# A change to a kernel

A Trainium2 kernel in raw Bass. Each change is traced through the code before it is run; then its result is given, and at the end why.

## The inputs

From the reference program:

~~~python
D_MODEL = 1024
BATCH = 1
SEQ = 1024
DEPTH = 1
DEC_BATCH = 8
DEC_SEQ = 1
PAST_LEN = 256
PAGE_SIZE = 128
N_HEADS = 8
HEAD_DIM = 64
ATT_WIDTH = N_HEADS * HEAD_DIM
IDX_HEADS = 4
IDX_DIM = 64
TOPK_MAX = 256
Q_BLOCK = 128
N_BUCKETS = 32
MAX_DISTANCE = 128
SSM_WIDTH = 512
GROUP = 16
N_GROUPS = SSM_WIDTH // GROUP
STATE_DIM = 64
DT_MIN = 0.001
DT_MAX = 0.1
D_FF = 4 * D_MODEL
CONV_W = 3
EPS = 1e-6
SPLITS = (ATT_WIDTH, ATT_WIDTH, ATT_WIDTH, IDX_HEADS * IDX_DIM, IDX_DIM, IDX_HEADS, SSM_WIDTH, D_MODEL, D_MODEL)
IN_WIDTH = sum(SPLITS)
kernel_name = "dsa_s5_gated_hybrid_step"
~~~

The reference program's inputs, by name, type and shape:

~~~text
x_prompt: float32 [1, 1024, 1024]
x_sample: float32 [8, 1, 1024]
cache_k: float32 [1, 20, 128, 8, 64]
cache_v: float32 [1, 20, 128, 8, 64]
cache_kidx: float32 [1, 20, 128, 64]
state_ssm_re: float32 [1, 8, 32, 64]
state_ssm_im: float32 [1, 8, 32, 64]
state_conv: float32 [1, 8, 2, 8192]
page_table: int32 [8, 2]
rel_bias: float32 [32, 8]
w_in: float32 [1, 1024, 4420]
g_pre_mix: float32 [1, 1024]
g_post_mix: float32 [1, 1024]
lam_re: float32 [1, 32, 64]
lam_im: float32 [1, 32, 64]
log_dt: float32 [1, 32]
b_re: float32 [1, 32, 64, 16]
b_im: float32 [1, 32, 64, 16]
c_re: float32 [1, 32, 16, 64]
c_im: float32 [1, 32, 16, 64]
d_skip: float32 [1, 512]
w_glu: float32 [1, 512, 512]
b_glu: float32 [1, 512]
w_att_out: float32 [1, 512, 1024]
w_ssm_out: float32 [1, 512, 1024]
w_o: float32 [1, 1024, 1024]
g_pre_ffn: float32 [1, 1024]
g_post_ffn: float32 [1, 1024]
w_up: float32 [1, 1024, 8192]
conv_w: float32 [1, 3, 8192]
conv_b: float32 [1, 8192]
w_down: float32 [1, 4096, 1024]
~~~

## The kernel

This version passes the check below. Parts that the changes do not touch are left out, as marked.

~~~python
from contextlib import ExitStack
import itertools
import math
import numpy as np
import concourse.bass as bass
from concourse import mybir
ALU = mybir.AluOpType
ACT = mybir.ActivationFunctionType
AX = mybir.AxisListType
F32 = mybir.dt.float32
F32R = mybir.dt.float32r
I32 = mybir.dt.int32
P = 128
D = 1024
KD = D // P
NP = 1024
NS = 8
T = NP + NS
NT = NP // P
TILES = [(i * P, P) for i in range(NT)] + [(NP, NS)]
CH = T // 3
BANK = 512
H, HD = 8, 64
AW = H * HD
JH, ID = 4, 64
# ... lines 26 to 30 left out
SW, GC, NG, ST = 512, 16, 32, 64
# ... lines 32 to 41 left out
    pe.matmul(out, wh, xh, start=first, stop=False)
    pe.matmul(out, wh, xl, start=False, stop=False)
    return pe.matmul(out, wl, xh, start=False, stop=last)
def project(pe, ps, slot, wh, wl, xh, xl, kt, m=P, first=True, last=True):
# ... lines 46 to 51 left out
def thirds(ps, slot, m=P):
# ... lines 53 to 55 left out
def newton_rstd(dve, rstd, std, var, done, base=0):
    dve.reciprocal(rstd[:, :], std[:, :]).then_inc(done, 1)
    dve.wait_ge(done, base + 1)
    dve.tensor_tensor(std[:, :], rstd[:, :], rstd[:, :], ALU.mult).then_inc(done, 1)
    dve.wait_ge(done, base + 2)
    dve.tensor_tensor(std[:, :], std[:, :], var[:, :], ALU.mult).then_inc(done, 1)
    dve.wait_ge(done, base + 3)
    dve.tensor_scalar(std[:, :], std[:, :], -0.5, 1.5, ALU.mult, ALU.add).then_inc(done, 1)
    dve.wait_ge(done, base + 4)
    dve.tensor_tensor(rstd[:, :], rstd[:, :], std[:, :], ALU.mult).then_inc(done, 1)
    dve.wait_ge(done, base + 5)
def phase_norm(nc, g):
    with ExitStack() as ctx:
        sb = lambda n, s, d=F32: ctx.enter_context(nc.sbuf_tensor(n, s, d))
# ... lines 70 to 78 left out
        sem = g.sem
# ... lines 80 to 125 left out
        def _(dve):
# ... lines 127 to 134 left out
            def low_part(i):
                t0, n = TILES[i]
                dve.wait_ge(hi_done, i + 1)
                dve.tensor_tensor(g.hT_l[:, :, t0:t0 + n],
                                  psf[:, (i % 2) * 1024:(i % 2) * 1024 + 1024].rearrange(
                                      "p (k t) -> p k t", k=KD)[:, :, 0:n],
                                  g.hT_h[:, :, t0:t0 + n].bitcast(F32), ALU.subtract).then_inc(lo_done, 1)
# ... lines 142 to 168 left out
class SsmParameters:
    def __init__(self, nc, stack, sem, table):
        sb = lambda n, s, d=F32: stack.enter_context(nc.sbuf_tensor("r_" + n, s, d, side="right"))
        self.sgn, self.swap = sb("sgn", [P, 1]), sb("swap", [P, P])
        self.bb_x, self.bb_s, self.c_x, self.c_s = (
            table[:, 2 * n:2 * n + 2, :].rearrange("p h m -> p (h m)").rearrange("p (g c) -> p g c", c=GC) for n in range(4))
        self.pr, self.pi = sb("pr", [P, NG, L + 1]), sb("pi", [P, NG, L + 1])
        self.qr, self.qi = sb("qr", [P, NG, L]), sb("qi", [P, NG, L])
        self.wr, self.wi = sb("wr", [P, NG]), sb("wi", [P, NG])
        self.rad = sb("rad", [P, NG])
        self.dsk = sb("dsk", [GC, NG])
        self.lr, self.li, self.dt = sb("lr", [P, NG]), sb("li", [P, NG]), sb("dt", [P, NG])
        self.ki = sb("ki", [P, NG], I32)
        (self.par_in, self.bc_in, self.lam_turned, self.lam_copied, self.c_turned, self.c_copied, self.act_par,
         self.dve_par, self.steps, self.setup_done) = (sem("r_" + n) for n in (
             "par_in", "bc_in", "lam_turned", "lam_copied", "c_turned", "c_copied", "act_par", "dve_par", "steps",
             "setup_done"))
# ... lines 186 to 217 left out
        ps = g.ps
# ... lines 219 to 224 left out
        ps = g.ps
# ... lines 226 to 232 left out
        ps, steps = g.ps, [0]
# ... lines 234 to 338 left out
def phase_mix(nc, g):
    GB, NBATCH = 4, NG // 4
    US0 = 32
    with ExitStack() as ctx:
        sb = lambda n, s, d=F32: ctx.enter_context(nc.sbuf_tensor("j_" + n, s, d))
        ps, par = g.ps, g.par
        sem = lambda n: g.sem("j_" + n)
# ... lines 346 to 348 left out
        wst = sb("wst", [P, 2, KD, P])
        wh = sb("wh", [P, 2, KD, P], F32R)
        wl = sb("wl", [P, 2, KD, P], F32R)
# ... lines 352 to 356 left out
        NK = NT - 2
# ... lines 358 to 361 left out
        count, one = sb("count", [P, NK]), sb("one", [P, 1])
# ... lines 363 to 408 left out
        w_in = [sem(f"w_in{i}") for i in range(2)]
        w_hi, w_lo, third_done, evac = (sem(s) for s in ("w_hi", "w_lo", "third_done", "evac"))
# ... lines 411 to 448 left out
        def _(sp):
            def load_w(v):
                col, n, _ = units[v]
                if v >= 2:
                    sp.wait_ge(w_lo, v - 1)
                sp.dma_start(wst[:, v % 2, :, 0:n], wv[:, :, col:col + n]).then_inc(w_in[v % 2], 16)
# ... lines 455 to 457 left out
            def tok_store(n):
                kind, m = units[turned_units[n]][2], n % 4
                cs = slice(m * P, (m + 1) * P)
# ... lines 461 to 469 left out
            def load_u(b):
# ... lines 471 to 476 left out
                cs = slice(b * GB * GC, (b + 1) * GB * GC)
                sp.dma_start(u_tok[:, :, :], g.d_u.rearrange("p (g i) -> p g i", g=NG)[:, b * GB:(b + 1) * GB, :]).then_inc(u_in, 16)
                sp.dma_start(us_tok[:, :], g.d_us[:, cs]).then_inc(u_in, 16)
# ... lines 480 to 494 left out
            for v in range(NU):
# ... lines 496 to 508 left out
                if v == UK + 2:
                    sp.wait_ge(d_out, 16 * H)
                    table = g.d_bias[:, P - 1:P - 1 + P * (DIST - 1)].rearrange("h (p m) -> p h m", m=DIST - 1)
                    for h in range(0, H, 4):
                        sp.dma_start(g.t8[:, h:h + 4, :], table[:, h:h + 4, 0:2 * P]).then_inc(t8_in, 16)
# ... lines 514 to 535 left out
                if v == UK:
                    sp.wait_ge(last_copied, 1)
                    for half, (pd, sd) in enumerate(((g.ssm_re_prompt, g.ssm_re_sample), (g.ssm_im_prompt, g.ssm_im_sample))):
                        cs = slice(half * ST, (half + 1) * ST)
                        sp.dma_start(pd, xlt[:, cs]).then_inc(last_out, 16)
                        sp.dma_start(sd.rearrange("s g p -> (s g) p").rearrange("(t r) p -> r t p", r=P),
                                     x1t[:, :, cs]).then_inc(last_out, 16)
# ... lines 543 to 557 left out
        def _(pool):
# ... lines 559 to 563 left out
            def low(v):
                s, n = v % 2, units[v][1]
                pool.wait_ge(w_hi, v + 1)
                pool.tensor_tensor(wl[:, s, :, 0:n], wst[:, s, :, 0:n], wh[:, s, :, 0:n].bitcast(F32),
                                   ALU.subtract).then_inc(w_lo, 1)
                pool.wait_ge(w_lo, v + 1)
# ... lines 570 to 621 left out
            for v in range(UQ + 1, NU):
# ... lines 623 to 628 left out
                if v == UV + 1:
                    pool.wait_ge(t8_in, 16 * 2)
                    pool.wait_ge(b31_ready, 1)
                    pool.tensor_tensor(g.t8[:, :, :], g.t8[:, :, :], over(g.b31[:, :], 2 * P), ALU.subtract).then_inc(t8_ready, 1)
                    pool.wait_ge(t8_ready, 1)
        @block.scalar
        def _(act):
            def high(v):
                s, n = v % 2, units[v][1]
                act.wait_ge(w_in[s], 16 * (v // 2 + 1))
                if v >= 2:
                    act.wait_ge(third_done, 3 * (v - 1))
                act.activation(wh[:, s, :, 0:n], wst[:, s, :, 0:n], ACT.Copy).then_inc(w_hi, 1)
# ... lines 642 to 668 left out
            def evacuate(v, c):
                _, n, kind = units[v]
                t, cs = 3 * v + c, slice(c * CH, (c + 1) * CH)
# ... lines 672 to 686 left out
                if v == UK + 2 and c == 0:
                    act.wait_ge(d_out, 16 * H)
# ... lines 689 to 796 left out
        def _(dve):
# ... lines 798 to 809 left out
            def count_from(limits, op=ALU.is_ge):
                done = counts[0]
# ... lines 812 to 815 left out
                dve.wait_ge(counted, done + NK)
# ... lines 817 to 848 left out
            def accumulate(s):
                i, c, n, h0 = scores[s]
                sc, own = g.mask[i - 2][:, c:c + n], g.mask[i - 2][:, i * P:(i + 1) * P]
# ... lines 852 to 931 left out
        def _(pe):
            def third(v, c):
                s, n, t = v % 2, units[v][1], 3 * v + c
                if c == 0:
                    pe.wait_ge(w_lo, v + 1)
# ... lines 937 to 1007 left out
            def turn(n):
# ... lines 1009 to 1016 left out
                if kind == "k":
                    pe.wait_ge(d_copied, H)
# ... lines 1019 to 1120 left out
DIST = 383
# ... lines 1122 to 1126 left out
def phase_attention(nc, g):
    with ExitStack() as ctx:
        sb = lambda n, s, d=F32: ctx.enter_context(nc.sbuf_tensor("t_" + n, s, d))
        ps, sem = g.ps, lambda n: g.sem("t_" + n)
# ... lines 1131 to 1172 left out
        def _(sp):
# ... lines 1174 to 1176 left out
            sp.dma_start(g.table[:, :], g.page_table.rearrange("b n -> (b n)").unsqueeze(0)).then_inc(tab_in, 16)
# ... lines 1178 to 1183 left out
            for n, (dst, src) in enumerate((
# ... lines 1185 to 1187 left out
                    (g.gT[:, :, :], g.d_g), (g.w_glu_st[:, :, :], g.w_glu.rearrange("(k p) n -> p k n", p=P)))):
# ... lines 1189 to 1217 left out
        def _(act):
            def probs(n, e):
                k, w = 2 * n + e, (n // 4 + 1) * P
                act.wait_ge(nmx_done, k + 1)
                act.activation(lg[:, k % NLG, 0:w], lg[:, k % NLG, 0:w], ACT.Exp,
# ... lines 1223 to 1234 left out
            def y_high(n):
                i, m = divmod(n, 4)
                act.wait_ge(yn_done, n + 1)
                act.activation(g.ya_h[:, m, i * P:(i + 1) * P], yn[:, n % 2, :], ACT.Copy).then_inc(yh_done, 1)
            for n in range(NPAIR + 4):
# ... lines 1240 to 1250 left out
                if 3 <= n < NPAIR + 3:
                    y_high(n - 3)
        @block.vector
        def _(dve):
# ... lines 1255 to 1285 left out
            def y_low(n):
                i, m = divmod(n, 4)
                dve.wait_ge(yh_done, n + 1)
                o = g.ya_h[:, m, i * P:(i + 1) * P]
                dve.tensor_tensor(g.ya_l[:, m, i * P:(i + 1) * P], yn[:, n % 2, :], o.bitcast(F32),
                                  ALU.subtract).then_inc(yl_done, 1)
            for n in range(NPAIR + 4):
# ... lines 1293 to 1300 left out
                if n >= 4:
                    y_low(n - 4)
# ... lines 1303 to 1365 left out
def phase_late(nc, g):
    BH = NS * H
    NTH = 3 * 4
    with ExitStack() as ctx:
        sb = lambda n, s, d=F32: ctx.enter_context(nc.sbuf_tensor("a_" + n, s, d))
        ps, sem = g.ps, lambda n: g.sem("a_" + n)
        gT, wst = g.gT, g.w_glu_st
        wh, wl = sb("wh", [P, 4, SW], F32R), sb("wl", [P, 4, SW], F32R)
        with ExitStack() as after_gate:
            late_v = after_gate.enter_context(nc.sbuf_tensor("a_late_v", [P, 4, 2, AW], F32))
        xh, xl = sb("xh", [P, 4, T], F32R), sb("xl", [P, 4, T], F32R)
        sg = sb("sg", [P, 2, T])
        kk, prod = sb("k", [P, 2, 2, AW]), sb("prod", [P, 2, AW])
# ... lines 1379 to 1381 left out
        rel_rep = sb("rel_rep", [NB, NS, H])
        bias = sb("bias", [BH, SK])
        wcol, wtmp = sb("wcol", [NS * JH, 1]), sb("wtmp", [NS * JH, NS])
        qm = sb("qm", [ID, NS, NS * JH])
        kxT = sb("kxT", [ID, 2, SK])
        sc32 = sb("sc32", [NS * JH, SK])
        sc = sb("sc", [NS, SK])
        m8 = sb("m8", [NS, 8])
        lgT = sb("lgT", [P, 2, BH])
        self8, self64, selfc = sb("self8", [NS, H]), sb("self64", [BH, H]), sb("selfc", [BH, 1])
        lg, dmsk = sb("lg", [BH, SK]), sb("dmsk", [BH, SK])
        mx, nmx, den, rden = (sb(n, [BH, 1]) for n in ("mx", "nmx", "den", "rden"))
        pself = sb("pself", [BH, NS])
        DIAG = BH + H
        pT = sb("pT", [P, NS * BH + NS * DIAG])
# ... lines 1397 to 1404 stand in the diff
            sem(n) for n in ("w_hi", "w_lo", "x_hi", "x_lo", "third", "sig", "gated", "y_hi", "y_lo"))
        zero, picked, setup, w_done, w_read, kx_turned, kx_copied, sc_done, sc_ready, sum_done, sum_read, sel = (
            sem(n) for n in ("zero", "picked", "setup", "w_done", "w_read", "kx_turned", "kx_copied", "sc_done", "sc_ready",
                             "sum_done", "sum_read", "sel"))
        q_spread, k_used, lgt_ready, lg_done, self_ready, self_done, self_read, msk_done, bias_done, bias_read = (
            sem(n) for n in ("q_spread", "k_used", "lgt_ready", "lg_done", "self_ready", "self_done", "self_read",
                             "msk_done", "bias_done", "bias_read"))
# ... lines 1412 to 1419 stand in the diff
        def _(sp):
            for dst, src in ((qs, g.d_qs), (ks, g.k_sample), (vs, g.v_sample)):
                sp.dma_start(dst[:, :], src).then_inc(row_in, 16)
            for b in range(NS):
                pages = [sp.value_load(g.table[0:1, 2 * b + q:2 * b + q + 1], min_val=0, max_val=g.cache_k.shape[0] - 1)
                         for q in range(2)]
                if b >= 2:
                    sp.wait_ge(k_used, b - 1)
# ... lines 1428 to 1438 stand in the diff
            def y_low(m):
# ... lines 1440 to 1445 stand in the diff
                ks_ = slice(2 * j, 2 * j + 2)
# ... lines 1447 to 1461 stand in the diff
            def index_copy(b):
                act.wait_ge(kx_turned, b + 1)
                if b >= 2:
                    act.wait_ge(sc_done, b - 1)
                act.activation(kxT[:, b % 2, 0:PAST], ps[0:ID, 3 + b % 2, 0:PAST], ACT.Copy)
                act.activation(kxT[:, b % 2, PAST:SK], g.skw[0:ID, b:b + 1], ACT.Copy).then_inc(kx_copied, 1)
            def sigmoid(t):
                m, c = divmod(t, 3)
                act.wait_ge(third, t + 1)
                if m >= 2 and c == 0:
                    act.wait_ge(y_lo, m - 1)
                act.activation(sg[:, m % 2, c * CH:(c + 1) * CH], ps[:, c, 0:CH], ACT.Sigmoid, bias=g.b_l[:, m:m + 1]).then_inc(sig, 1)
# ... lines 1474 to 1490 stand in the diff
            act.wait_ge(zero, 2)
            for q in range(2):
# ... lines 1493 to 1498 stand in the diff
            def step(ins):
                ins.then_inc(dv, 1)
                steps[0] += 1
                dve.wait_ge(dv, steps[0])
            def x_low(k):
                dve.wait_ge(x_hi, k + 1)
                dve.tensor_tensor(xl[:, k, :], gT[:, k, :], xh[:, k, :].bitcast(F32), ALU.subtract).then_inc(x_lo, 1)
            def key_dots(b):
                dve.wait_ge(k_in[b % 2], 32 * (b // 2 + 1))
                dve.wait_ge(q_spread, b + 1)
                if b:
                    dve.wait_ge(lgt_ready, b)
                dve.tensor_tensor(prod[:, :, :], kk[:, b % 2, :, :],
                                  ps[:, q_bank(b), :].unsqueeze(1).broadcast_to([P, 2, AW]), ALU.mult).then_inc(k_used, 1)
                dve.wait_ge(k_used, b + 1)
                dve.tensor_reduce(lgT[:, :, b * H:(b + 1) * H], prod[:, :, :].rearrange("p q (h c) -> p q h c", h=H),
                                  AX.X, ALU.add).then_inc(lgt_ready, 1)
            def gate(m):
                dve.wait_ge(sig, 3 * m + 3)
                dve.tensor_tensor(sg[:, m % 2, :], sg[:, m % 2, :], gT[:, m, :], ALU.mult).then_inc(gated, 1)
# ... lines 1519 to 1523 left out
            qmf = qm[:, :, :].rearrange("p b n -> p (b n)")
            for j in range(JH):
# ... lines 1526 to 1540 stand in the diff
            dve.tensor_copy(sc[:, :], ps[0:NS, 5, 0:SK]).then_inc(sum_read, 1)
# ... lines 1542 to 1559 stand in the diff
            dve.wait_ge(self_read, 1)
            dve.wait_ge(msk_done, 1)
# ... lines 1562 to 1570 stand in the diff
            step(dve.scalar_tensor_tensor(out=lg[:, PAST:SK], in0=selfc[:, :], scalar=0.125, in1=dmsk[:, PAST:SK],
# ... lines 1572 to 1577 stand in the diff
            dve.tensor_scalar(pself[:, :], ownT64[0:BH, :], lg[:, PAST:SK], None, ALU.mult).then_inc(p_ready, 1)
            dve.wait_ge(y_done, 1)
            dve.tensor_tensor(yb[:, :].rearrange("p (h c) -> p h c", h=H), ps[:, 7, :].rearrange("p (h c) -> p h c", h=H),
# ... lines 1581 to 1584 left out
            step(dve.tensor_tensor(g.ya_l[:, :, NP:T], yf[:, :, :], g.ya_h[:, :, NP:T].bitcast(F32), ALU.subtract))
        @block.tensor
        def _(pe):
# ... lines 1588 to 1591 left out
                    mm = pe.transpose(ps[0:ID, 3 + b % 2, q * P:(q + 1) * P], g.kx[:, b, q, :], g.ident[:, :])
                mm.then_inc(kx_turned, 1)
            def spread_q(b):
# ... lines 1595 to 1614 stand in the diff
                mm.then_inc(third, 1)
            pe.wait_ge(setup, 1)
            pe.matmul(ps[0:NS * JH, 6, 0:NS], jsel[ID:ID + JH, :], g.skw[ID:ID + JH, :], start=True, stop=True).then_inc(w_done, 1)
            pe.matmul(ps[0:BH, 5, 0:SK], rel_rep[:, :, :].rearrange("p b h -> p (b h)"), onehot[:, :],
                      start=True, stop=True).then_inc(bias_done, 1)
            index_turn(0)
# ... lines 1621 to 1658 stand in the diff
                mm = pe.transpose(ps[0:BH, 6, q * P:(q + 1) * P], lgT[:, q, :], g.ident[:, :])
            mm.then_inc(lg_done, 1)
            pe.wait_ge(p_ready, 1)
            pe.wait_ge(self_read, 1)
            for q in range(2):
                pe.transpose(ps[:, 4, q * BH:(q + 1) * BH], lg[:, q * P:(q + 1) * P], g.ident[0:BH, 0:BH])
            pe.transpose(ps[0:NS, 4, 2 * BH:3 * BH], pself[:, :], g.ident[0:BH, 0:BH]).then_inc(p_turned, 1)
            pe.wait_ge(p_copied, 1)
            pe.matmul(ps[0:BH, 7, :], psT[:, :], vs[:, :], start=True, stop=False, skip_group_check=True)
            for b in range(NS):
                pe.wait_ge(v_in[b], 32)
                for q in range(2):
                    o = q * NS * BH + b * BH
                    mm = pe.matmul(ps[q * BH:(q + 1) * BH, 7, :], pT[:, o:o + BH], v_page(b, q),
                                   start=(b == 0 and q == 1), stop=(b == NS - 1), skip_group_check=True)
            mm.then_inc(y_done, 1)
            pe.wait_ge(y_own, 1)
            for m in range(4):
                mm = pe.matmul(ps[:, 4, m * NS:(m + 1) * NS], yb[:, m * P:(m + 1) * P], ownT64[:, :], start=True, stop=True)
# ... lines 1678 to 1695 stand in the diff
        conv_in, taps_turned, taps_copied, conv_turned, conv_copied, conv_step, row_out = (
            sem(n) for n in ("conv_in", "taps_turned", "taps_copied", "conv_turned", "conv_copied", "conv_step", "row_out"))
# ... lines 1698 to 1712 stand in the diff
                if m == 1:
                    for j in range(3):
                        sp.dma_start(cst[:, j, :], g.conv_w[j, :].rearrange("(t p) -> t p", p=P)).then_inc(conv_in, 16)
# ... lines 1716 to 1718 left out
            sp.wait_ge(row_out, 16)
        @block.gpsimd
        def _(pool):
# ... lines 1722 to 1736 stand in the diff
                if m == 3:
                    act.wait_ge(taps_turned, 1)
                    act.activation(g.cw[:, :, :].rearrange("p j t -> p (j t)"), ps[:, 6, 0:4 * FT], ACT.Copy).then_inc(taps_copied, 1)
# ... lines 1740 to 1744 left out
        def _(dve):
            def w(j):
                return g.cw[:, j, :].unsqueeze(1).broadcast_to([P, NS, FT])
            def old_rows():
                dve.wait_ge(taps_copied, 1)
                dve.wait_ge(conv_copied, 1)
                dve.tensor_tensor(tmp[:, :, :], sc[:, :, 0, :], w(0), ALU.mult).then_inc(conv_step, 1)
                dve.tensor_tensor(sc[:, :, 1, :], sc[:, :, 1, :], w(1), ALU.mult).then_inc(conv_step, 1)
                dve.wait_ge(conv_step, 2)
# ... lines 1754 to 1759 stand in the diff
                dve.wait_ge(done, 2 * m + 1)
                if m:
                    dve.wait_ge(m_lo, m)
                dve.tensor_tensor(as_thirds(ma[:, :]), thirds(ps, 0), as_thirds(gt[:, s, 0, :]), ALU.mult).then_inc(prod, 1)
                dve.wait_ge(done, 2 * m + 2)
                dve.tensor_tensor(as_thirds(mb[:, :]), thirds(ps, 1), as_thirds(gt[:, s, 1, :]), ALU.mult).then_inc(prod, 1)
                dve.wait_ge(prod, 2 * m + 2)
                dve.tensor_tensor(ma[:, :], ma[:, :], mb[:, :], ALU.add).then_inc(merged, 1)
                dve.wait_ge(m_hi, m + 1)
                dve.tensor_tensor(g.xT_l[:, m, :], ma[:, :], g.xT_h[:, m, :].bitcast(F32), ALU.subtract).then_inc(m_lo, 1)
                if m == 5:
                    old_rows()
        @block.tensor
# ... lines 1773 to 1779 stand in the diff
                    if (m, q) == (2, 1):
                        pe.wait_ge(conv_in, 16 * 5)
# ... lines 1782 to 1789 left out
                    project(pe, ps, q, wh[:, s, 4 * q:4 * q + 4, :], wl[:, s, 4 * q:4 * q + 4, :], xh, xl, 4).then_inc(done, 1)
def phase_out(nc, g):
    with ExitStack() as ctx:
        sb = lambda n, s, d=F32: ctx.enter_context(nc.sbuf_tensor("o_" + n, s, d))
        ps, sem = g.ps, lambda n: g.sem("o_" + n)
        psf = ps[:, :, :].rearrange("p b c -> p (b c)")
        wst = sb("wst", [P, 2, D])
        wh, wl = sb("wh", [P, KD, D], F32R), sb("wl", [P, KD, D], F32R)
# ... lines 1798 to 1805 left out
        w_in = [sem(f"w_in{i}") for i in range(2)]
        x_in = [sem(f"x_in{i}") for i in range(2)]
        w_hi, w_lo, g_in, done, z_done, ss_done, var_done, std_done, r_done, x2_done, xn_done, turned, hi_done, lo_done = (
            sem(n) for n in ("w_hi", "w_lo", "g_in", "done", "z_done", "ss_done", "var_done", "std_done", "r_done",
# ... lines 1810 to 1812 left out
        block = ctx.enter_context(nc.Block())
# ... lines 1814 to 1816 left out
        def _(sp):
            wv = g.w_o.rearrange("(k p) n -> p k n", p=P)
            for k in range(KD):
                if k >= 2:
                    sp.wait_ge(w_lo, k - 1)
                sp.dma_start(wst[:, k % 2, :], wv[:, k, :]).then_inc(w_in[k % 2], 16)
# ... lines 1823 to 1842 left out
        def _(pool):
            for k in range(KD):
                pool.wait_ge(w_hi, k + 1)
                pool.tensor_tensor(wl[:, k, :], wst[:, k % 2, :], wh[:, k, :].bitcast(F32), ALU.subtract).then_inc(w_lo, 1)
# ... lines 1847 to 1849 left out
        def _(act):
            for k in range(KD):
                act.wait_ge(w_in[k % 2], 16 * (k // 2 + 1))
                act.activation(wh[:, k, :], wst[:, k % 2, :], ACT.Copy).then_inc(w_hi, 1)
# ... lines 1854 to 1861 left out
            def high(i):
                t0, n = TILES[i]
                act.wait_ge(turned, i + 1)
                act.activation(g.xT_h[:, :, t0:t0 + n], yb[:, :, 0:n], ACT.Copy).then_inc(hi_done, 1)
            for i in range(9):
                n = rows(i)
                act.wait_ge(done, i + 1)
# ... lines 1869 to 1875 left out
                if i == 8:
                    high(6)
# ... lines 1878 to 1880 left out
                if 2 <= i < 8:
                    high(i - 2)
            high(7)
            high(8)
        @block.vector
        def _(dve):
# ... lines 1887 to 1895 left out
            def low(i):
                t0, n = TILES[i]
                dve.wait_ge(hi_done, i + 1)
                dve.tensor_tensor(g.xT_l[:, :, t0:t0 + n], yb[:, :, 0:n], g.xT_h[:, :, t0:t0 + n].bitcast(F32), ALU.subtract).then_inc(lo_done, 1)
# ... lines 1900 to 1920 left out
        def _(pe):
# ... lines 1922 to 1929 left out
            def products(i, k):
                t0, n = TILES[i]
                for q, (x_, w) in enumerate(((g.xT_h, wh), (g.xT_h, wl), (g.xT_l, wh))):
# ... lines 1933 to 1936 left out
            for k in range(KD):
                pe.wait_ge(w_lo, k + 1)
                for i in range(LEAD):
                    mm = products(i, k)
                    if k == KD - 1:
                        mm.then_inc(done, 1)
            for i in range(LEAD, 9):
# ... lines 1944 to 1946 left out
                mm.then_inc(done, 1)
                for j in {3: (0,), 4: (1,), 5: (2,), 6: (3, 4), 7: (5,), 8: (6, 7, 8)}[i]:
                    turn(j)
class FfnWeights:
    def __init__(self, nc, stack, sem):
        sb = lambda n, d=F32: stack.enter_context(nc.sbuf_tensor("f_" + n, [P, 2, 8 * P], d))
        self.wst, self.wh, self.wl = sb("wst"), sb("wh", F32R), sb("wl", F32R)
        self.w_in = [sem(f"f_w_in{i}") for i in range(2)]
        self.w_hi, self.w_lo = sem("f_w_hi"), sem("f_w_lo")
    def load_first(self, sp, g, j):
        up_v = g.w_up.rearrange("(k p) n -> p k n", p=P)
        sp.dma_start(self.wst[:, j, :].rearrange("p (k n) -> p k n", k=KD),
                     up_v[:, :, j * FF:j * FF + P]).then_inc(self.w_in[j], 16)
    def high_first(self, act, j):
        act.wait_ge(self.w_in[j], 16)
        act.activation(self.wh[:, j, :], self.wst[:, j, :], ACT.Copy).then_inc(self.w_hi, 1)
    def low_first(self, pool, j):
        pool.wait_ge(self.w_hi, j + 1)
        pool.tensor_tensor(self.wl[:, j, :], self.wst[:, j, :], self.wh[:, j, :].bitcast(F32),
                           ALU.subtract).then_inc(self.w_lo, 1)
def phase_ffn(nc, g):
    with ExitStack() as ctx:
        sb = lambda n, s, d=F32: ctx.enter_context(nc.sbuf_tensor("f_" + n, s, d))
        ps, sem = g.ps, lambda n: g.sem("f_" + n)
        wst, wh, wl = g.ffn.wst, g.ffn.wh, g.ffn.wl
# ... lines 1972 to 1987 left out
        w_in, w_hi, w_lo = g.ffn.w_in, g.ffn.w_hi, g.ffn.w_lo
        up_done, up_evac, down_done, down_evac = (sem(n) for n in ("up_done", "up_evac", "down_done", "down_evac"))
        tap0, tap0s, tap1, conv, gelu, prod, g_hi, g_lo, kept_cols, zero = (
            sem(n) for n in ("tap0", "tap0s", "tap1", "conv", "gelu", "prod", "g_hi", "g_lo", "kept_cols", "zero"))
# ... lines 1992 to 2003 left out
        def _(sp):
            def load(j, s, it, q):
                if not isinstance(j, int) or j >= 2:
                    sp.wait_ge(w_lo, j - 1)
                if q < 4:
                    src = up_v[:, :, bass.ds(up_cols(it, q), P)]
                    dst = wst[:, s, :].rearrange("p (k n) -> p k n", k=KD)
                else:
                    src = down_v[:, bass.ds((it - 1) * 2, 2), (q - 4) * BANK:(q - 3) * BANK]
                    dst = wst[:, s, :].rearrange("p (k n) -> p k n", k=2)
                sp.dma_start(dst, src).then_inc(w_in[s], 16)
# ... lines 2015 to 2044 left out
        def _(pool):
            def low(j, s):
                pool.wait_ge(w_hi, j + 1)
                pool.tensor_tensor(wl[:, s, :], wst[:, s, :], wh[:, s, :].bitcast(F32), ALU.subtract).then_inc(w_lo, 1)
# ... lines 2049 to 2069 left out
        def _(act):
            def high(it, q):
                if isinstance(it, int) and it in (0, NG2):
                    s, uses = (q % 2, 16 * (q // 2 + 1)) if it == 0 else (q % 2, 16 * (NJOB // 2))
                else:
                    s, uses = q % 2, it * 48 + 16 * ((q - 2) // 2 + 1)
                act.wait_ge(w_in[s], uses)
                if isinstance(it, int) and it == NG2:
                    act.wait_ge(down_done, (NG2 - 2) * 8 + 4 * (q - 3))
                elif q >= 2:
                    act.wait_ge(up_done, it * 4 + (q - 1))
                elif isinstance(it, int) and it == 1:
                    act.wait_ge(up_done, q + 3)
                elif not isinstance(it, int) or it > 1:
                    act.wait_ge(down_done, it * 8 + (4 * q - 12))
                act.activation(wh[:, s, :], wst[:, s, :], ACT.Copy).then_inc(w_hi, 1)
# ... lines 2086 to 2098 left out
            def gate(it, r, par):
                m = it * 2 + r
                act.wait_ge(conv, m * 2 + 1)
                act.activation(acc[:, 0, :], acc[:, 0, :], ACT.Gelu_apprx_tanh).then_inc(gelu, 1)
            def part(it, r, par):
                m = it * 2 + r
                act.wait_ge(prod, m + 1)
# ... lines 2106 to 2151 left out
        def _(dve):
# ... lines 2153 to 2166 left out
            def product(it, r, par):
# ... lines 2168 to 2170 left out
                dve.tensor_tensor(acc[:, 0, :], acc[:, 0, :], acc[:, 1, :], ALU.mult).then_inc(prod, 1)
            def low(it, r, par):
                m = it * 2 + r
                dve.wait_ge(g_hi, m + 1)
                dve.tensor_tensor(gl[:, par, r, :], acc[:, 0, :], gh[:, par, r, :].bitcast(F32), ALU.subtract).then_inc(g_lo, 1)
# ... lines 2176 to 2234 left out
        def _(pe):
            def ups(it, q, j, s):
                u, r = it * 4 + q, q % 2
                pe.wait_ge(w_lo, j + 1)
# ... lines 2239 to 2242 left out
                w3, l3 = (w[:, s, :].rearrange("p (k n) -> p k n", k=KD) for w in (wh, wl))
                project(pe, ps, r, w3, l3, g.xT_h, g.xT_l, KD).then_inc(up_done, 1)
            def downs(it, j0, par, ups_before=True):
                pe.wait_ge(g_lo, it * 2)
                for m in range(8):
                    if m % 4 == 0:
                        pe.wait_ge(w_lo, j0 + (m // 4 + 1))
# ... lines 2250 to 2253 left out
                    w3, l3 = (w[:, m // 4, :].rearrange("p (k n) -> p k n", k=2)[:, :, (m % 4) * P:(m % 4 + 1) * P]
                              for w in (wh, wl))
# ... lines 2256 to 2287 left out
PER_LAYER = ["cache_k", "cache_v", "cache_kidx", "state_ssm_re", "state_ssm_im", "state_conv", "w_in", "g_pre_mix",
             "g_post_mix", "lam_re", "lam_im", "log_dt", "b_re", "b_im", "c_re", "c_im", "d_skip", "w_glu", "b_glu",
             "w_att_out", "w_ssm_out", "w_o", "g_pre_ffn", "g_post_ffn", "w_up", "conv_w", "conv_b", "w_down"]
class Program:
    def __init__(self, ins, outs):
# ... lines 2293 to 2297 left out
        self.cache_v = ins["cache_v"][0].rearrange("n p h d -> n p (h d)")
# ... lines 2299 to 2302 left out
        self.w_in = ins["w_in"][0]
# ... lines 2304 to 2315 left out
        self.w_att_out = ins["w_att_out"][0]
        self.w_ssm_out = ins["w_ssm_out"][0]
# ... lines 2318 to 2349 left out
def build(nc, ins, outs):
    g = Program(ins, outs)
    def scratch(name, shape):
        return nc.dram_tensor(name, shape, F32, kind="Internal").ap()
    g.d_gates = scratch("d_gates", (P, 16, T))
    g.d_g = scratch("d_g", (P, 4, T))
    g.d_bias = scratch("d_bias", (H, P * DIST))
# ... lines 2357 to 2360 left out
    def sem(name):
        taken.append(nc.alloc_semaphore(name))
        return taken[-1]
    g.sem = sem
    def place(stack, name, shape, dt=F32, side=None):
        return stack.enter_context(nc.sbuf_tensor("g_" + name, shape, dt, side=side))
    with ExitStack() as ctx:
        g.ps = ctx.enter_context(nc.psum_tensor("ps", [P, 8, BANK], F32))
        g.ident = place(ctx, "ident", [P, P])
        g.cw, g.conv0 = place(ctx, "cw", [P, 4, FT]), place(ctx, "conv0", [P, FT, NS])
        with ExitStack() as branches:
            with ExitStack() as att:
# ... lines 2373 to 2377 left out
                g.t8, g.nci, g.b31 = place(att, "t8", [P, H, 2 * P]), place(att, "nci", [P, P]), place(att, "b31", [P, H])
# ... lines 2379 to 2389 left out
                g.ya_h, g.ya_l = (place(branches, n, [P, 4, T], F32R, "right") for n in ("ya_h", "ya_l"))
                right = lambda n, s, d=F32: place(branches, n, s, d, "right")
                g.table, g.kx = right("table", [1, NS * 2], I32), right("kx", [P, NS, 2, ID])
                g.sqi, g.skw = right("sqi", [P, 2, NS]), right("skw", [68, NS])
                g.own, g.ownT32, g.ownT64 = right("own", [NS, NS * JH + NS * H]), right("ownT32", [NS * JH, NS]), right("ownT64", [P, NS])
                g.hsel, g.jsel = right("hsel", [P, H]), right("jsel", [P, NS * JH])
                g.rel_s, g.onehot_s = right("rel_s", [NB, H]), right("onehot_s", [NB, SK])
                g.b_l = right("b_l", [P, 4])
                with ExitStack() as before_gate:
                    g.gT = place(before_gate, "gT", [P, 4, T], F32, "right")
# ... lines 2400 to 2405 stand in the diff
        g.ffn = FfnWeights(nc, ctx, sem)
        phase_out(nc, g)
        g.fT, g.kept = place(ctx, "fT", [P, KD, T]), place(ctx, "kept", [FT, 10, P])
        phase_ffn(nc, g)
def shape_constants():
    f = np.float32
    starts = np.array(bucket_of_distance())
    own = np.eye(NS, dtype=f)
    bucket = lambda d: (starts[np.maximum(d, 0)][None] == np.arange(NB)[:, None]).astype(f)
    return {
# ... lines 2416 to 2421 left out
        "c_own": np.concatenate([np.repeat(own, JH, 1), np.repeat(own, H, 1)], 1),
        "c_own32": np.repeat(own, JH, 0),
        "c_own64": np.repeat(own, H, 0),
        "c_headsel": np.tile(np.eye(H, dtype=f), (NS, 1)),
        "c_jsel": np.tile(np.eye(JH, dtype=f), (1, NS)),
    }
_INS = ["x_prompt", "x_sample", "page_table", "rel_bias"] + PER_LAYER
_OUTS = [
    ("y_prompt", (NP, D), (1, NP, D)), ("y_sample", (NS, D), (NS, 1, D)),
    ("k_prompt", (NP, AW), (1, 1, NP, H, HD)), ("v_prompt", (NP, AW), (1, 1, NP, H, HD)),
# ... lines 2432 to 2434 left out
    ("k_sample", (NS, AW), (1, NS, 1, H, HD)), ("v_sample", (NS, AW), (1, NS, 1, H, HD)),
# ... lines 2436 to 2439 left out
def kernel(**inputs):
# ... lines 2441 to 2445 left out
    ins = {n[3:]: nc.dram_tensor(n, a.shape, mybir.dt.from_np(a.dtype), kind="ExternalInput").ap()
           for n, a in arrays.items()}
    outs = {n: nc.dram_tensor("out_" + n, shape, F32, kind="ExternalOutput").ap() for n, shape, _ in _OUTS}
    build(nc, ins, outs)
    r = _run(nc, [arrays], core_ids=[0])
    return tuple(np.asarray(r.results[0]["out_" + n]).reshape(shape) for n, _, shape in _OUTS)
~~~

## The check

Each version is built for the chip and then run in the instruction-level simulator with its race detector on. The run must end, and the outputs must be finite and agree with the reference within bounds. A version can fail by a data race, a semaphore race, a deadlock, NaN or inf, wrong values, a read of memory that it has not written, or a refusal by the build. The simulator fills memory that was never written with NaN and refuses most reads of bytes that still belong to an earlier tile.

## Change 1, to the kernel above

~~~diff
--- before.py
+++ after.py
@@ -1397,8 +1397,9 @@
         psT = sb("psT", [NS, BH])
         yb = sb("yb", [P, AW])
         yf = sb("yf", [P, 4, NS])
+        one = sb("one", [BH, 1])
         own, ownT32, ownT64, hsel, jsel, rel_t, onehot = g.own, g.ownT32, g.ownT64, g.hsel, g.jsel, g.rel_s, g.onehot_s
-        row_in = sem("row_in")
+        row_in, one_set = sem("row_in"), sem("one_set")
         k_in = [sem(f"k_in{i}") for i in range(2)]
         v_in = [sem(f"v_in{b}") for b in range(NS)]
         w_hi, w_lo, x_hi, x_lo, third, sig, gated, y_hi, y_lo = (
@@ -1412,8 +1413,9 @@
         nmx_done, exp_done, p_ready, p_turned, p_copied, y_done, y_own, y_summed, dv = (
             sem(n) for n in ("nmx_done", "exp_done", "p_ready", "p_turned", "p_copied", "y_done", "y_own", "y_summed", "dve_step"))
         block = ctx.enter_context(nc.Block())
+        Q_BANKS = [7, 7, 7, 7, 7, 3, 7, 3]
         def q_bank(b):
-            return 7 if b % 2 == 0 else 3
+            return Q_BANKS[b]
         def v_page(b, q):
             return first_v[:, b, q, :] if b < 4 else late_v[:, b - 4, q, :]
         @block.sync
@@ -1428,11 +1430,14 @@
                 for q in range(2):
                     sp.dma_start(kk[:, b % 2, q, :], g.cache_k[bass.ds(pages[q], 1), :, :].rearrange(
                         "a p c -> p (a c)")).then_inc(k_in[b % 2], 16)
+            for m in range(2):
+                g.mw.load(sp, g, m)
         @block.gpsimd
         def _(pool):
-            def load_v(b):
-                pages = [pool.value_load(g.table[0:1, 2 * b + q:2 * b + q + 1], min_val=0, max_val=g.cache_v.shape[0] - 1)
-                         for q in range(2)]
+            def pages_of(b):
+                return [pool.value_load(g.table[0:1, 2 * b + q:2 * b + q + 1], min_val=0, max_val=g.cache_v.shape[0] - 1)
+                        for q in range(2)]
+            def load_v(b, pages):
                 for q in range(2):
                     pool.dma_start(v_page(b, q), g.cache_v[bass.ds(pages[q], 1), :, :].rearrange(
                         "a p c -> p (a c)")).then_inc(v_in[b], 16)
@@ -1440,6 +1445,7 @@
                 pool.wait_ge(y_hi, m + 1)
                 pool.tensor_tensor(g.ys_l[:, m, :], sg[:, m % 2, :], g.ys_h[:, m, :].bitcast(F32), ALU.subtract).then_inc(y_lo, 1)
             pool.memset(qm[:, :, :], 0.0).then_inc(zero, 1)
+            pool.memset(one[:, :], 0.0).then_inc(one_set, 1)
             pool.tensor_copy(pick[:, :, :], over(own[:, NS * JH::H], P)).then_inc(picked, 1)
             pool.memset(pT[:, :], 0.0).then_inc(zero, 1)
             for j in range(2):
@@ -1447,15 +1453,16 @@
                 pool.wait_ge(w_hi, j + 1)
                 pool.tensor_tensor(wl[:, ks_, :], wst[:, ks_, :], wh[:, ks_, :].bitcast(F32), ALU.subtract).then_inc(w_lo, 1)
             for b in range(4):
-                load_v(b)
+                load_v(b, pages_of(b))
+            late_pages = [pages_of(b) for b in range(4, NS)]
             pool.wait_ge(w_lo, 2)
             y_low(0)
             y_low(1)
-            y_low(2)
             pool.wait_ge(third, NTH)
             pool.wait_ge(x_lo, 4)
             for b in range(4, NS):
-                load_v(b)
+                load_v(b, late_pages[b - 4])
+            y_low(2)
             y_low(3)
         @block.scalar
         def _(act):
@@ -1474,17 +1481,29 @@
             def y_high(m):
                 act.wait_ge(gated, m + 1)
                 act.activation(g.ys_h[:, m, :], sg[:, m % 2, :], ACT.Copy).then_inc(y_hi, 1)
-            for b in range(NS):
+            def w_high(j):
+                act.activation(wh[:, 2 * j:2 * j + 2, :], wst[:, 2 * j:2 * j + 2, :], ACT.Copy).then_inc(w_hi, 1)
+            def x_high(k):
+                act.activation(xh[:, k, :], gT[:, k, :], ACT.Copy).then_inc(x_hi, 1)
+            w_high(0)
+            x_high(0)
+            index_copy(0)
+            x_high(1)
+            w_high(1)
+            x_high(2)
+            x_high(3)
+            for b in range(1, NS):
                 index_copy(b)
-                if b < 2:
-                    act.activation(wh[:, 2 * b:2 * b + 2, :], wst[:, 2 * b:2 * b + 2, :], ACT.Copy).then_inc(w_hi, 1)
-                elif b < 6:
-                    act.activation(xh[:, b - 2, :], gT[:, b - 2, :], ACT.Copy).then_inc(x_hi, 1)
-            for t in range(NTH):
+                if b <= 5:
+                    sigmoid(b - 1)
+            for t in range(5, NTH):
                 sigmoid(t)
-                if t % 3 == 1 and t > 3:
-                    y_high(t // 3 - 1)
-            y_high(3)
+                if t in (5, 7, 10):
+                    y_high({5: 0, 7: 1, 10: 2}[t])
+            for m in range(2):
+                g.mw.high(act, m)
+            act.wait_ge(one_set, 1)
+            act.activation(one[:, :], one[:, :], ACT.Exp)
             act.wait_ge(nmx_done, 1)
             act.activation(lg[:, :], lg[:, :], ACT.Exp, bias=nmx[:, 0:1], accum_out=den[:, 0:1]).then_inc(exp_done, 1)
             act.wait_ge(p_turned, 1)
@@ -1493,6 +1512,7 @@
                 act.activation(pT[:, q * NS * BH:q * NS * BH + NS * DIAG].rearrange("p (b x) -> p b x", x=DIAG)[:, :, 0:H],
                                ps[:, 4, q * BH:(q + 1) * BH].rearrange("p (b h) -> p b h", h=H), ACT.Copy)
             act.activation(psT[:, :], ps[0:NS, 4, 2 * BH:3 * BH], ACT.Copy).then_inc(p_copied, 1)
+            y_high(3)
         @block.vector
         def _(dve):
             steps = [0]
@@ -1526,15 +1546,18 @@
                 r = (j % 2) * ID
                 dve.tensor_copy(qmf[:, j:j + (NS * JH + JH) * (NS - 1) + 1:NS * JH + JH], g.sqi[r:r + ID, j // 2, :])
             dve.tensor_copy(rel_rep[:, :, :], rel_t[:, :].unsqueeze(1).broadcast_to([NB, NS, H])).then_inc(setup, 1)
+            x_low(0)
             dve.wait_ge(w_done, 1)
             step(dve.tensor_tensor(wtmp[:, :], ps[0:NS * JH, 6, 0:NS], ownT32[:, :], ALU.mult))
             dve.tensor_reduce(wcol[:, :], wtmp[:, :], AX.X, ALU.add).then_inc(w_read, 1)
             dve.wait_ge(w_read, 1)
             dve.wait_ge(bias_done, 1)
             dve.tensor_copy(bias[:, :], ps[0:BH, 5, 0:SK]).then_inc(bias_read, 1)
-            for k in range(4):
+            for k in range(1, 4):
                 x_low(k)
-            key_dots(0)
+            for b in range(4):
+                key_dots(b)
+            gate(0)
             dve.wait_ge(sc_done, NS)
             dve.tensor_scalar(sc32[:, :], ps[0:NS * JH, 6, 0:SK], 0.0, wcol[:, 0:1], ALU.max, ALU.mult).then_inc(sc_ready, 1)
             dve.wait_ge(sum_done, 1)
@@ -1542,18 +1565,16 @@
             dve.wait_ge(sum_read, 1)
             rounds = STOPK // 8
             take_largest(rounds // 2)
-            key_dots(1)
+            key_dots(4)
+            gate(1)
             take_largest(rounds - rounds // 2)
             dve.tensor_scalar(sc[:, :], sc[:, :], -3.2e38, HIDE, ALU.is_gt, ALU.mult).then_inc(sel, 1)
-            key_dots(2)
-            gate(0)
+            key_dots(5)
             dve.wait_ge(row_in, 16 * 3)
             step(dve.tensor_tensor(ks[:, :], ks[:, :], qs[:, :], ALU.mult))
             dve.tensor_reduce(self8[:, :], ks[:, :].rearrange("p (h c) -> p h c", h=H), AX.X, ALU.add).then_inc(self_ready, 1)
-            key_dots(3)
-            key_dots(4)
-            gate(1)
-            key_dots(5)
+            key_dots(6)
+            key_dots(7)
             dve.wait_ge(self_done, 1)
             step(dve.tensor_tensor(self64[:, :], ps[0:BH, 4, 0:H], hsel[0:BH, :], ALU.mult))
             dve.tensor_reduce(selfc[:, :], self64[:, :], AX.X, ALU.add).then_inc(self_read, 1)
@@ -1562,9 +1583,6 @@
             dve.wait_ge(bias_read, 1)
             step(dve.tensor_tensor(dmsk[:, :], ps[0:BH, 5, 0:SK], bias[:, :], ALU.add))
             gate(2)
-            key_dots(6)
-            key_dots(7)
-            gate(3)
             dve.wait_ge(lg_done, 1)
             dve.scalar_tensor_tensor(out=lg[:, 0:PAST], in0=ps[0:BH, 6, 0:PAST], scalar=0.125, in1=dmsk[:, 0:PAST],
                                      op0=ALU.mult, op1=ALU.add)
@@ -1572,6 +1590,7 @@
                                           op0=ALU.mult, op1=ALU.add))
             step(dve.tensor_reduce(mx[:, :], lg[:, :], AX.X, ALU.max))
             dve.tensor_scalar(nmx[:, :], mx[:, :], -1.0, None, ALU.mult).then_inc(nmx_done, 1)
+            gate(3)
             dve.wait_ge(exp_done, 1)
             step(dve.reciprocal(rden[:, :], den[:, :]))
             step(dve.tensor_scalar(lg[:, :], lg[:, :], rden[:, 0:1], None, ALU.mult))
@@ -1595,20 +1614,20 @@
                 if b == 0:
                     pe.wait_ge(picked, 1)
                     pe.wait_ge(row_in, 16 * 3)
-                if b == 1:
+                if b == 5:
                     pe.wait_ge(kx_copied, NS)
-                if b >= 2:
-                    pe.wait_ge(k_used, b - 1)
+                before = [c for c in range(b) if q_bank(c) == q_bank(b)]
+                if before:
+                    pe.wait_ge(k_used, before[-1] + 1)
                 pe.matmul(ps[:, q_bank(b), :], pick[:, b, :], qs[:, :], start=True, stop=True).then_inc(q_spread, 1)
             def glu(t):
                 m, c = divmod(t, 3)
-                if t == 0:
-                    pe.wait_ge(w_lo, 2)
                 if t >= 3:
                     pe.wait_ge(sig, t - 2)
                 for k in range(4):
                     if t == 0:
                         pe.wait_ge(x_lo, k + 1)
+                        pe.wait_ge(w_lo, k // 2 + 1)
                     for n, (w, x) in enumerate(((wh, xh), (wh, xl), (wl, xh))):
                         mm = pe.matmul(ps[:, c, 0:CH], w[:, k, m * P:(m + 1) * P], x[:, k, c * CH:(c + 1) * CH],
                                        start=(k == 0 and n == 0), stop=(k == 3 and n == 2))
@@ -1621,38 +1640,33 @@
             for b in range(NS):
                 if b + 1 < NS:
                     index_turn(b + 1)
-                if b == 2:
-                    spread_q(0)
+                if b in (2, 4, 6):
+                    spread_q(b // 2 - 1)
                 pe.wait_ge(kx_copied, b + 1)
                 if b == 0:
                     pe.wait_ge(w_read, 1)
                 pe.matmul(ps[0:NS * JH, 6, 0:SK], qm[:, b, :], kxT[:, b % 2, :], start=(b == 0), stop=(b == NS - 1)).then_inc(sc_done, 1)
-            spread_q(1)
+                if b < 5:
+                    glu(b)
+            spread_q(3)
             pe.wait_ge(sc_ready, 1)
             pe.wait_ge(bias_read, 1)
             pe.matmul(ps[0:NS, 5, 0:SK], ownT32[:, :], sc32[:, :], start=True, stop=True).then_inc(sum_done, 1)
-            glu(0)
-            glu(1)
-            glu(2)
-            spread_q(2)
-            glu(3)
-            glu(4)
-            spread_q(3)
             glu(5)
-            pe.wait_ge(self_ready, 1)
-            pe.matmul(ps[0:BH, 4, 0:H], own[:, NS * JH:], self8[:, :], start=True, stop=True).then_inc(self_done, 1)
+            spread_q(4)
             glu(6)
-            spread_q(4)
+            spread_q(5)
+            glu(7)
+            glu(8)
             pe.wait_ge(sel, 1)
             pe.wait_ge(sum_read, 1)
             pe.matmul(ps[0:BH, 5, 0:SK], own[:, NS * JH:], sc[:, :], start=True, stop=True).then_inc(msk_done, 1)
-            glu(7)
-            glu(8)
-            spread_q(5)
+            spread_q(6)
             glu(9)
-            spread_q(6)
+            spread_q(7)
+            pe.wait_ge(self_ready, 1)
+            pe.matmul(ps[0:BH, 4, 0:H], own[:, NS * JH:], self8[:, :], start=True, stop=True).then_inc(self_done, 1)
             glu(10)
-            spread_q(7)
             glu(11)
             pe.wait_ge(lgt_ready, NS)
             for q in range(2):
@@ -1678,18 +1692,32 @@
             mm.then_inc(y_summed, 1)
 FT = 2 * FF // P
 NG2 = FF // P // 2
+class MergeWeights:
+    def __init__(self, nc, stack, sem):
+        sb = lambda n, d=F32: stack.enter_context(nc.sbuf_tensor("m_" + n, [P, 2, 8, P], d, side="right"))
+        self.wst, self.wh = sb("wst"), sb("wh", F32R)
+        self.w_in = [sem(f"m_w_in{i}") for i in range(2)]
+        self.w_hi = sem("m_w_hi")
+    def load(self, sp, g, m):
+        wa = g.w_att_out.rearrange("(k p) n -> p k n", p=P)
+        wb = g.w_ssm_out.rearrange("(k p) n -> p k n", p=P)
+        s, cs = m % 2, slice(m * P, (m + 1) * P)
+        sp.dma_start(self.wst[:, s, 0:4, :], wa[:, :, cs]).then_inc(self.w_in[s], 16)
+        sp.dma_start(self.wst[:, s, 4:8, :], wb[:, :, cs]).then_inc(self.w_in[s], 16)
+    def high(self, act, m):
+        act.wait_ge(self.w_in[m % 2], 32 * (m // 2 + 1))
+        act.activation(self.wh[:, m % 2, :, :], self.wst[:, m % 2, :, :], ACT.Copy).then_inc(self.w_hi, 1)
 def phase_merge(nc, g):
     with ExitStack() as ctx:
         sb = lambda n, s, d=F32: ctx.enter_context(nc.sbuf_tensor("m_" + n, s, d))
         ps, sem = g.ps, lambda n: g.sem("m_" + n)
-        wst = sb("wst", [P, 2, 8, P])
-        wh, wl = sb("wh", [P, 2, 8, P], F32R), sb("wl", [P, 2, 8, P], F32R)
+        wst, wh, wl = g.mw.wst, g.mw.wh, sb("wl", [P, 2, 8, P], F32R)
         gt = sb("gt", [P, 2, 2, T])
         ma, mb = sb("ma", [P, T]), sb("mb", [P, T])
-        w_in = [sem(f"w_in{i}") for i in range(2)]
         g_in = [sem(f"g_in{i}") for i in range(2)]
-        w_hi, w_lo, done, prod, merged, m_hi, m_lo = (
-            sem(n) for n in ("w_hi", "w_lo", "done", "prod", "merged", "m_hi", "m_lo"))
+        w_hi = g.mw.w_hi
+        w0_lo, w_lo, done, prod, merged, m_hi, m_lo = (
+            sem(n) for n in ("w0_lo", "w_lo", "done", "prod", "merged", "m_hi", "m_lo"))
         psf = ps[:, :, :].rearrange("p b c -> p (b c)")
         cst, sst = sb("cst", [FT, 4, P]), sb("sst", [FT, 2 * NS, P])
         sc, tmp = sb("sc", [P, NS, 2, FT]), sb("tmp", [P, NS, FT])
@@ -1698,15 +1726,13 @@
         block = ctx.enter_context(nc.Block())
         @block.sync
         def _(sp):
-            wa = g.w_att_out.rearrange("(k p) n -> p k n", p=P)
-            wb = g.w_ssm_out.rearrange("(k p) n -> p k n", p=P)
             for m in range(8):
-                s, cs = m % 2, slice(m * P, (m + 1) * P)
+                s = m % 2
                 if m >= 2:
-                    sp.wait_ge(w_lo, m - 1)
-                sp.dma_start(wst[:, s, 0:4, :], wa[:, :, cs]).then_inc(w_in[s], 16)
-                sp.dma_start(wst[:, s, 4:8, :], wb[:, :, cs]).then_inc(w_in[s], 16)
-                if m >= 2:
+                    sp.wait_ge(w0_lo, 1)
+                    if m >= 3:
+                        sp.wait_ge(w_lo, m - 2)
+                    g.mw.load(sp, g, m)
                     sp.wait_ge(merged, m - 1)
                 sp.dma_start(gt[:, s, 0, :], g.d_gates[:, m, :]).then_inc(g_in[s], 16)
                 sp.dma_start(gt[:, s, 1, :], g.d_gates[:, 8 + m, :]).then_inc(g_in[s], 16)
@@ -1722,15 +1748,14 @@
             for m in range(8):
                 s = m % 2
                 pool.wait_ge(w_hi, m + 1)
-                pool.tensor_tensor(wl[:, s, :, :], wst[:, s, :, :], wh[:, s, :, :].bitcast(F32), ALU.subtract).then_inc(w_lo, 1)
+                if m:
+                    pool.tensor_tensor(wl[:, s, :, :], wst[:, s, :, :], wh[:, s, :, :].bitcast(F32), ALU.subtract).then_inc(w_lo, 1)
         @block.scalar
         def _(act):
             for m in range(9):
-                if m < 8:
-                    act.wait_ge(w_in[m % 2], 32 * (m // 2 + 1))
-                    if m >= 2:
-                        act.wait_ge(done, 2 * (m - 1))
-                    act.activation(wh[:, m % 2, :, :], wst[:, m % 2, :, :], ACT.Copy).then_inc(w_hi, 1)
+                if 2 <= m < 8:
+                    act.wait_ge(done, 2 * (m - 1))
+                    g.mw.high(act, m)
                 if m:
                     act.wait_ge(merged, m)
                     act.activation(g.xT_h[:, m - 1, :], ma[:, :], ACT.Copy).then_inc(m_hi, 1)
@@ -1754,6 +1779,8 @@
                 dve.tensor_tensor(tmp[:, :, :], tmp[:, :, :], sc[:, :, 1, :], ALU.add).then_inc(conv_step, 1)
                 dve.wait_ge(conv_step, 3)
                 dve.tensor_tensor(g.conv0[:, :, :].rearrange("p t b -> p b t"), tmp[:, :, :], w(3), ALU.add).then_inc(conv_step, 1)
+            dve.wait_ge(w_hi, 1)
+            dve.tensor_tensor(wl[:, 0, :, :], wst[:, 0, :, :], wh[:, 0, :, :].bitcast(F32), ALU.subtract).then_inc(w0_lo, 1)
             for m in range(8):
                 s = m % 2
                 dve.wait_ge(g_in[s], 32 * (m // 2 + 1))
@@ -1773,7 +1800,10 @@
         def _(pe):
             for m in range(8):
                 s = m % 2
-                pe.wait_ge(w_lo, m + 1)
+                if m:
+                    pe.wait_ge(w_lo, m)
+                else:
+                    pe.wait_ge(w0_lo, 1)
                 for q, (xh, xl) in enumerate(((g.ya_h, g.ya_l), (g.ys_h, g.ys_l))):
                     if m:
                         pe.wait_ge(prod, 2 * m - 1 + q)
@@ -2400,6 +2430,7 @@
                     g.w_glu_st = place(before_gate, "w_glu_st", [P, 4, SW], F32, "right")
                 g.ys_h, g.ys_l = right("ys_h", [P, 4, T], F32R), right("ys_l", [P, 4, T], F32R)
                 phase_attention(nc, g)
+            g.mw = MergeWeights(nc, branches, sem)
             phase_late(nc, g)
             g.xT_h, g.xT_l = (place(ctx, n, [P, KD, T], F32R) for n in ("xT_h", "xT_l"))
             phase_merge(nc, g)
~~~

### Trace

**1. The diff in order.**
- phase_late gains `one` [64,1] and semaphore `one_set`.
- `q_bank` now follows `[7,7,7,7,7,3,7,3]`.
- sp adds `g.mw.load` for m = 0, 1.
- Pool reads the late page numbers early, memsets `one`, and moves `y_low(2)` after the late V loads.
- ACT gets a new order of `w_high`, `x_high`, `index_copy`, `sigmoid`, `y_high`, then `mw.high` twice, an Exp on `one`, and `y_high(3)` last.
- DVE moves `x_low(0)`, `key_dots` and `gate`.
- PE interleaves `glu(0..4)` with the index matmuls and reorders `spread_q`, self and mask matmuls, over banks 0-7.
- `MergeWeights` places `m_wst` and `m_wh` on the right side. phase_merge drops its own copies, `w0_lo` covers slot 0, and `w_lo` now counts from m = 1.

**2. Space.** Per partition during phase_late:
- Left ctx: ident 512 + cw 1024 + conv0 2048 = 3584 (FT = 64).
- Right: ya 33024, kx 4096, small tables about 1.8 KB, ys 33024, so about 72.0 KB; mw adds 2·8192 = 16384.
- phase_late: wh/wl 16384, xh/xl 33024, sg 8256, kk 8192, prod 4096, small printed tensors about 16 KB. With plausible sizes for `first_v` (16384), qs/ks/vs (6144) and pick (4096), about 112.5 KB.

The sum is near 204.5 KB, against about 208 KiB (about 212,800 B) usable. The declarations of `first_v`, qs and `pick` are left out, so the total is an estimate. It has about 8 KB of room. In phase_merge, wst and wh only change side, so its sum is unchanged.

**3. Overlaid bytes.** `before_gate` closes before `ys_h` and `ys_l` are placed, so `ys_h` takes the bytes of `gT`, and `ys_l` covers `w_glu_st`. Does an earlier `y_high` destroy a live `gT` row? `y_high(m)` waits `gated >= m + 1`, and `gate(m)` is the last reader of row m. x_low of every row preceded the first glu, whose `third` fed `sig`. `y_low` follows `pool.wait_ge(w_lo, 2)`, after both reads of the staging weights. `mw` is placed beyond the 33024 bytes of ys, which exceed gT + w_glu_st = 24704, so it touches neither. `late_v` shares bytes with `xh`, and its loads still follow `wait_ge(third, NTH)` and `wait_ge(x_lo, 4)`. Closed.

**4. First glu.** PE at b = 0 needs `kx_copied` 1 and `w_read` 1. ACT does w_high(0), x_high(0), index_copy(0). `kx_turned` 1 comes from `index_turn(0)` after `setup`, which DVE gives before x_low(0). DVE then passes `w_done` and `bias_done`, both issued earlier by PE, and does x_low(1..3). In glu(0), k = 0, 1 need `w_lo` 1, which covers rows 0:2, and k = 2, 3 need `w_lo` 2. `x_lo >= k+1` covers xl and, through `x_hi`, xh. No cycle.

**5. The index loop.** ACT order: ic1, s0, ic2, s1, ic3, s2, ic4, s3, ic5, s4, ic6, ic7. PE at trip b needs `kx_copied` b+1.
- b = 2 needs ic2, behind s0, which needs glu(0): done at b = 0.
- b = 4 needs ic4, behind s2, which needs glu(2): done at b = 2.
- b = 6 needs ic6, behind s4, which needs glu(4): done at b = 4.
- ic(b) needs `sc_done` b-1, given one trip earlier.

glu(3) waits `sig` 1 and glu(4) `sig` 2, both already reachable. Bank 6's open accumulation is untouched by glu in banks 0-2; the Trainium skill's PSUM page confines the first matmul's clear to its own bank. The guard inside `index_turn` is left out but unchanged.

**6. spread_q and key_dots.** Bank 7 users are b = 0,1,2,3,4,6. `before[-1] + 1` gives waits `k_used` 1,2,3,4 for b = 1..4 and 5 for b = 6. Bank 3: b = 5 waits `kx_copied` 8, so every index copy has read it, and b = 7 waits `k_used` 6. DVE reads through the same `q_bank`, so banks agree. PE issues spread 0,1,2 at trips 2,4,6 and 3 after the loop, before waiting `sc_ready`. DVE runs key_dots(0..3) and gate(0) before `sc_done`; gate(0) needs `sig` 3, from s2. `kk` loads wait `k_used` b-1, satisfied in turn. Closed.

**7. The later stretch.** After sum:
- glu(5) needs sig 3, spread_q(4) needs k_used 4, and DVE reaches key_dots(4) after `sum_read`.
- gate(1) needs sig 6 from s5.
- glu(6), (7), (8) need sig 4, 5, 6. s6 needs `y_lo` 1, from y_high(0) after gate(0). s9 needs `y_lo` 2, from y_high(1) after gate(1).
- PE waits `sel`, which DVE gives after gate(1) and before key_dots(5).
- spread_q(6) needs 5, glu(9) sig 7, spread_q(7) needs key_dots(5), whose spread_q(5) came earlier.
- `self_ready` follows key_dots(5), and DVE waits `self_done` only after key_dots(7).

Does the self matmul overwrite bank 4 while an index copy reads it? spread_q(5)'s `kx_copied >= 8` comes earlier on PE. The lg transposes in bank 6 follow `sc_ready`.

**8. The tail on ACT.** y_high(2) at t = 10 needs gate(2), which sits before `lg_done`; gate(2) needs sig 9. `mw.high(0)` waits `w_in[0]` 32; sp reaches the load after `k_used` 6, which depends on nothing later on ACT. Then `one_set`, Exp, `nmx_done`. `one` was memset by Pool, so the Exp reads written bytes. gate(3) needs sig 12, already issued before `nmx_done` is waited. y_high(3) needs gated 4, then Pool's y_low(3). Pool's y_low(2) now follows the late loads, but sg slot 0 has no writer after gate(2). `wait_ge(y_lo, 2)` for m = 3 needs only y_low(1). Does a late Pool step block V? The loads wait `third` 12, not y_hi 3. Closed.

**9. phase_merge counts.** `w_hi` enters at 2. DVE computes slot 0 and gives `w0_lo`. Pool's low(m) makes `w_lo` = m.
- sp at m = 2 waits `w0_lo`; m = 3 waits `w_lo` 1 = low(1); m = 4 waits 2; m = 7 waits 5 = low(5), same slot.
- ACT high(2) waits done 2 and `w_in[0]` 64, load 0 plus load 2; high(7) waits done 12 and 128. Every threshold needs all DMAs issued so far on that slot, so partial counts cannot meet it.
- PE waits `w_lo` m, or `w0_lo` for m = 0.
- Pool rewriting wl slot 0 at m = 2 waits w_hi 3, behind done 2, behind PE's use of slot 0 and so DVE's write.

sp waits `merged` m-1 only after load(m), so ACT's high(m) is not starved. `wst` slots 0 and 1 arrive with ACT's waits on both DMAs inside phase_late, before its block ends.

**10. Names and operands.** `m_wst`, `m_wh` and `m_w_hi` are no longer made in phase_merge, so no name is doubled. Pool touches no PSUM. The late page values hold eight registers together; their limit is not stated in the Trainium skill. The semaphore holder `FfnWeights` already spans phases with the same `sem`.

**11. Forecast.** No fault was found. The riskiest new access is spread_q(5) writing bank 3 while index copies could still read it, closed by `pe.wait_ge(kx_copied, NS)` at `b == 5`. The residual risk is space and the left-out lines. The forecast is a pass.

Verdict before the run: it passes the check (chance of passing: 87 in 100).

### Result

The version passed the check. It also gave the right result on a Trainium2 chip.

## Why change 1 passed

A near version failed with a semaphore race:

~~~text
SemaphoreRace: PE (I-10659) waits for semaphore $178 m_w_lo >= 1, which can be met by Pool (I-10512) (incremented it to 1) and also by DVE (I-10568) (incremented it to 2): on hardware the wait may pass after either.
~~~

From that version to this one:

~~~diff
--- before.py
+++ after.py
@@ -1717,5 +1717,6 @@
         g_in = [sem(f"g_in{i}") for i in range(2)]
         w_hi = g.mw.w_hi
-        w_lo, done, prod, merged, m_hi, m_lo = (sem(n) for n in ("w_lo", "done", "prod", "merged", "m_hi", "m_lo"))
+        w0_lo, w_lo, done, prod, merged, m_hi, m_lo = (
+            sem(n) for n in ("w0_lo", "w_lo", "done", "prod", "merged", "m_hi", "m_lo"))
         psf = ps[:, :, :].rearrange("p b c -> p (b c)")
         cst, sst = sb("cst", [FT, 4, P]), sb("sst", [FT, 2 * NS, P])
@@ -1729,5 +1730,7 @@
                 s = m % 2
                 if m >= 2:
-                    sp.wait_ge(w_lo, m - 1)
+                    sp.wait_ge(w0_lo, 1)
+                    if m >= 3:
+                        sp.wait_ge(w_lo, m - 2)
                     g.mw.load(sp, g, m)
                     sp.wait_ge(merged, m - 1)
@@ -1778,5 +1781,5 @@
                 dve.tensor_tensor(g.conv0[:, :, :].rearrange("p t b -> p b t"), tmp[:, :, :], w(3), ALU.add).then_inc(conv_step, 1)
             dve.wait_ge(w_hi, 1)
-            dve.tensor_tensor(wl[:, 0, :, :], wst[:, 0, :, :], wh[:, 0, :, :].bitcast(F32), ALU.subtract).then_inc(w_lo, 1)
+            dve.tensor_tensor(wl[:, 0, :, :], wst[:, 0, :, :], wh[:, 0, :, :].bitcast(F32), ALU.subtract).then_inc(w0_lo, 1)
             for m in range(8):
                 s = m % 2
@@ -1798,5 +1801,8 @@
             for m in range(8):
                 s = m % 2
-                pe.wait_ge(w_lo, m + 1)
+                if m:
+                    pe.wait_ge(w_lo, m)
+                else:
+                    pe.wait_ge(w0_lo, 1)
                 for q, (xh, xl) in enumerate(((g.ya_h, g.ya_l), (g.ys_h, g.ys_l))):
                     if m:
~~~

The likeliest break was the split of slot 0's low part away from Pool. In phase_merge DVE computes `wl[:, 0, :, :]` while Pool, under `if m:`, starts at m = 1. Two `g.mw.high` calls in phase_late have already raised `w_hi` to 2, so Pool's m = 1 instruction and DVE's slot 0 instruction can both start at once, and nothing orders them.

The near version ended both with `.then_inc(w_lo, 1)`. The message shows the outcome: PE's wait for `m_w_lo >= 1` could be met by Pool, which took it to 1, or by DVE, which took it to 2. If Pool came first, PE could use slot 0 of `wl` before DVE had written it.

Here DVE ends with `.then_inc(w0_lo, 1)` and PE's first trip does `pe.wait_ge(w0_lo, 1)`. `w_lo` has Pool as its only producer, so `pe.wait_ge(w_lo, m)` means that Pool's part m is done. The sync queue likewise waits `w0_lo` 1, then `w_lo` m - 2 from m = 3, before reloading a staging slot. In the kernel before the change, Pool made every `w_lo` increment. The deciding rule, one meaning per awaited count, comes from the message.

The trace in hindsight. The forecast was right. Step 9 decided it, with DVE giving `w0_lo` and Pool making `w_lo` equal m. It never asked what two engines on one count would do, and step 11 named bank 3 as the riskiest access instead.

Step 5 is false in "given one trip earlier". Index copy b waits `sc_done` b - 1, which the matmul of trip b - 2 gives: two trips before trip b. The absence of a cycle stands.

Step 2 rested on assumed sizes for `first_v`, the query, key and value rows and `pick`; the accepted build settles that the space fits. Step 10 left the register limit for eight page values open; the pass and the chip run settle that this build works. Step 5 relied on the left-out guard in `index_turn`.

To carry over. When a change moves one of a loop's producers to another engine, check whether both still increment one semaphore and some wait on it leaves out an increment that is ordered neither after that wait nor after the increments it counted; if so, give the moved producer its own semaphore and recount every waiter on the old one.
